# A change to a kernel

A Trainium2 kernel in raw Bass. Each change is traced through the code before it is run; then its result is given, and at the end why.

## The inputs

From the reference program:

~~~python
D_MODEL = 1024
BATCH = 1
SEQ = 512
DEPTH = 1
DEC_BATCH = 8
DEC_SEQ = 8
PAST_LEN = 256
PAGE_SIZE = 128
HEAD_DIM = 64
CONV_DIM = 512
CONV_WIDTH = 3
DIL_PAIRS = ((128, 1), (512, 4), (2048, 16))
DIL_GROUP_HEADS = 4
DIL_HEADS = DIL_GROUP_HEADS * len(DIL_PAIRS)
DIL_DIM = DIL_HEADS * HEAD_DIM
DIL_OUT_DIM = DIL_GROUP_HEADS * HEAD_DIM
DIL_BLOCK = 128
NSA_HEADS = 8
NSA_KV_HEADS = 2
NSA_GROUP = NSA_HEADS // NSA_KV_HEADS
NSA_Q_DIM = NSA_HEADS * HEAD_DIM
NSA_KV_DIM = NSA_KV_HEADS * HEAD_DIM
CMP_BLOCK = 32
CMP_STRIDE = 16
CMP_HIDDEN = 128
SEL_BLOCK = 64
SEL_TOPK = 16
SEL_FORCE = 1000.0
SEL_QCHUNK = 64
NSA_WINDOW = 512
WIN_BLOCK = 128
REL_BUCKETS = 32
REL_MAX_DIST = 2048
N_BIAS_HEADS = DIL_HEADS + NSA_HEADS
N_EXPERTS = 16
N_EXPERT_GROUPS = 4
EXPERTS_PER_GROUP = N_EXPERTS // N_EXPERT_GROUPS
TOP_K = 2
D_EXPERT = 512
MOE_BLOCK = 128
PLE_DIM = 256
DEEPNORM_ALPHA = (2 * DEPTH) ** 0.25
DEEPNORM_BETA = (8 * DEPTH) ** -0.25
LN_EPS = 1e-5
NEG = -1e30
~~~

The reference program's inputs, by name, type and shape:

~~~text
x_prompt: float32 [1, 512, 1024]
x_sample: float32 [8, 8, 1024]
state_conv: float32 [1, 8, 2, 512]
cache_dil_w128: float32 [1, 8, 128, 2, 4, 64]
cache_dil_w512: float32 [1, 8, 256, 2, 4, 64]
cache_dil_w2048: float32 [1, 8, 256, 2, 4, 64]
cache_nsa_win: float32 [1, 8, 256, 2, 2, 64]
cache_nsa_kv: float32 [1, 20, 128, 4, 2, 64]
page_table: int32 [8, 2]
p_prompt: float32 [1, 1, 512, 256]
p_sample: float32 [1, 8, 8, 256]
w_in: float32 [1, 1024, 8216]
conv_w: float32 [1, 3, 512]
cmp_pos: float32 [1, 2, 32, 64]
cmp_w1: float32 [1, 2, 2048, 128]
cmp_w2: float32 [1, 2, 128, 64]
w_branch_conv: float32 [1, 512, 1024]
w_branch_dil: float32 [1, 256, 1024]
w_branch_nsa: float32 [1, 512, 1024]
w_out: float32 [1, 1024, 1024]
ln1_g: float32 [1, 1024]
ln1_b: float32 [1, 1024]
ln2_g: float32 [1, 1024]
ln2_b: float32 [1, 1024]
router_w: float32 [1024, 16]
router_b: float32 [16]
expert_w_gate: float32 [1, 16, 1024, 512]
expert_w_up: float32 [1, 16, 1024, 512]
expert_w_down: float32 [1, 16, 512, 1024]
ple_w_gate: float32 [1, 1024, 1024]
ple_w_proj: float32 [1, 256, 1024]
rel_bias: float32 [32, 20]
~~~

## The kernel

This version passes the check below. Parts that the changes do not touch are left out, as marked.

~~~python
from contextlib import ExitStack
import numpy as np
import concourse.bass as bass
from concourse import mybir
F32 = mybir.dt.float32
I32 = mybir.dt.int32
U32 = mybir.dt.uint32
ALU = mybir.AluOpType
ACT = mybir.ActivationFunctionType
AX_X = mybir.AxisListType.X
P = 128
D = 1024
KC = D // P
# ... lines 14 to 19 left out
QT = SEQ // P
# ... lines 21 to 58 left out
    for kind, (step, reach) in enumerate([(1, 511), (1, 128), (4, 512), (16, 2048)]):
# ... lines 60 to 120 left out
    if kind in ("dil_q", "nsa_q"):
        return a % 2 == 1
    return kind in ACT_EMPTIES
def owners(tasks, by_act):
    done, out = [0, 0], []
    for kind, a in tasks:
# ... lines 127 to 141 left out
    kind, _, qt = unit
# ... lines 143 to 173 left out
N_EARLY = 4 * KC
# ... lines 175 to 210 left out
def fill_plan():
    fills = []
    for step in range(N_PAIRS + 1):
        fills += [("pair", v, f) for part in range(3) for v in turned_pairs(step) for f in pair_part(v, part)]
    for kind, a, b in SAMPLE_STEPS:
# ... lines 216 to 224 left out
PAIR_FILLS = [x for x in FILLS if x[0] == "pair"]
TILE_ORDER = [QT] + list(range(QT))
PLACE = {i: x for x, i in enumerate(TILE_ORDER)}
def later_tasks():
    t = []
    t += [("gate", (0, b)) for b in (1, 2)]
    for c in range(KC):
        if c + 1 < KC:
            t += [("gate", (c + 1, b)) for b in (1, 2)]
        t += [("branch", (c, b)) for b in (1, 2)]
    for x, i in enumerate(TILE_ORDER):
        t += [("mix", i)]
        if x:
            t += [("x1_T", (TILE_ORDER[x - 1], h)) for h in range(2)]
    first, final = TILE_ORDER[0], TILE_ORDER[-1]
    t += [("p_T", first), ("ple_gate", first), ("ple_proj", first)]
    t += [("x1_T", (final, h)) for h in range(2)] + [("router", 0)]
    t += [("p_T", i) for i in TILE_ORDER[1:]] + [("affinity", 0)]
    for i in TILE_ORDER[1:]:
# ... lines 244 to 253 stand in the diff
def weight_order():
    order = []
    for few in SETS:
        experts = list(dict.fromkeys(r for p in few for r in pass_owners(p)))
        order += [(r, j) for j in range(3) for r in experts]
    return order
WEIGHTS = weight_order()
WEIGHT_AT = {w: n for n, w in enumerate(WEIGHTS)}
NEXT_SET = {few: after for few, after in zip(SETS, SETS[1:] + ((),))}
# ... lines 263 to 269 stand in the diff
    at = {}
    for n, t in enumerate(proj):
        at[t] = n
    later = later_tasks()
    l_owner, l_act, l_dve = owners(later, later_by_act)
    lat = {t: n for n, t in enumerate(later)}
    fill_at = {f: n for n, f in enumerate(FILLS)}
    f_owner, f_act, f_dve = owners([(k, (w, f)) for k, w, f in FILLS], lambda k, a: k in ("pair", "probs") or (k == "keys" and a[1] % 2 == 1))
    ring_at = {f: n for n, f in enumerate(PAIR_FILLS)}
    def group_of(kind, a):
        if kind == "rows":
            return 4 + a[0], 0
# ... lines 282 to 284 left out
    for n, (kind, a) in enumerate(proj):
        if kind in FEATURE or kind == "rows":
            group_done[group_of(kind, a)[0]] = n + 1
    ctx = ExitStack()
    with ctx:
        arena = ctx.enter_context(nc.sbuf_tensor("arena", [P, 53200], F32))
        ps = ctx.enter_context(nc.psum_tensor("ps", [P, 8, 512], F32))
        def sem(name):
            return ctx.enter_context(nc.semaphore(name))
        def sems(name, n):
            return [sem(f"{name}{i}") for i in range(n)]
        def view(off, *shape):
            n = int(np.prod(shape))
            flat = arena[:, off:off + n]
            if len(shape) == 1:
                return flat
            names = "abcde"[:len(shape)]
            sizes = {c: s for c, s in zip(names, shape)}
            return flat.rearrange(f"p ({' '.join(names)}) -> p {' '.join(names)}", **sizes)
        def dram(name, shape, dt=F32):
            return nc.dram_tensor(name, shape, dt, kind="Internal").ap()
        xT = view(0, KC, TOK)
# ... lines 307 to 318 left out
        xtok = view(38904, NT, D)
# ... lines 320 to 351 left out
        early_gate = [view(30712 + 1536 * i, KC, P) for i in range(2)]
        early_conv = [view(31736 + 1536 * i, 4, P) for i in range(2)]
        gate_w = [view(o, KC, 2, 256) for o in (4608, 8704, 26616, 30712)]
        w_nsa = view(38904, 4, D)
        w_dil = view(43000, 2, D)
        sig = [view(50688 + 576 * i, TOK) for i in range(2)]
        gated = view(45048, TOK)
        mT = view(14976, KC, TOK)
        w_out = view(4608, KC, D)
        res = view(46720, NT, D)
        x1T = view(42112, KC, TOK)
        ln = view(38016, 4, D)
        ple_w = view(20480, KC, D)
        ple_p = view(28672, 2, D)
        p_tok = view(30720, NT, 256)
        pT = view(32000, 2, TOK)
        router_parts = view(33152, TOK)
        ple_sig = [view(33728 + 1024 * i, D) for i in range(2)]
        group_score = view(37744, NT, 4)
        group_hot = view(37764, NT, 4)
        pair_sums = view(37784, NT, 4, 6)
        ahead = view(35776, N_EXP, N_EXP)
        e_count, e_key, e_place, e_four, e_twelve, e_room, e_base, e_shift = (view(36032 + 16 * i, N_EXP) for i in range(8))
        e_seat, e_top = view(36160, N_EXP), view(36176, 1)
# ... lines 376 to 386 stand in the diff
        before = view(51968, P)
        ones = view(52096, P)
        ramp = view(52224, 52)
        unseen = view(52280, QT, PROMPT_CMP)
        conv_w = view(52404, 4, 3)
        token_f = view(52416, NT)
        rel = view(52424, 20)
        nsa_gate = view(52444, NT, 24)
        gate_s = view(52564, 4, 3)
        router_w = view(52576, KC, 16)
        router_wide = view(52576, KC * 16 + 16)
        pick = view(53100, 16)
# ... lines 399 to 418 left out
        x1_d = dram("x1_d", [TOK, D])
        list_d = dram("list_d", [P * N_BLOCK, 1], I32)
        y_d = dram("y_d", [N_BLOCK * P, D])
# ... lines 422 to 463 left out
        later_filled = sem("later_filled")
        act_later, dve_later = sem("act_later"), sem("dve_later")
# ... lines 466 to 474 left out
        xg_in = sems("xg_in", 2)
        x_turned, gated_done, up_done, h_turned, down_done = (sem(s) for s in
            ("x_turned", "gated_done", "up_done", "h_turned", "down_done"))
        act_x, dve_x, silu_done, h_ready, hT_ready = (sem(s) for s in ("act_x", "dve_x", "silu_done", "h_ready", "hT_ready"))
        half_down = sem("half_down")
        act_y, dve_y, y_stored = sem("act_y"), sem("dve_y"), sems("y_stored", 2)
        over = {name: sem("over_" + name) for name in
                ("w", "x", "x_turned", "act_x", "dve_x", "gated", "up", "silu", "h", "h_turned", "hT", "down",
# ... lines 483 to 487 left out
        def bank(n, b):
            return ps[:, 2 * (n % 4) + b, :]
        def pair(n):
            return ps[:, 2 * (n % 4):2 * (n % 4) + 2, :]
# ... lines 492 to 501 left out
        def product_parts(n, i, rows):
            if i < QT:
                return [(rows.rearrange("p (h c) -> p h c", h=2), pair(n))]
# ... lines 505 to 517 left out
        def weights_of(kind, a):
            g, col = group_of(kind, a)
            w = GROUPS[g][1]
            slot = wslot[g % WSLOTS][:, 0:KC * w].rearrange("p (k c) -> p k c", k=KC)
# ... lines 522 to 553 left out
        def pair_turned(v):
            return fill_at["pair", v, len(pair_fills(v)) - 1] + 1
        def pair_added(v):
            return ring_at["pair", v, len(pair_fills(v)) - 1] + 1
        def turn_bank(f):
            return ps[:, 4 + f % 2, :]
# ... lines 560 to 569 left out
        def later_emptied(eng, *task):
            wait_emptied(eng, l_owner, lat[task], act_later, dve_later)
# ... lines 572 to 574 left out
        def copy_rows(eng, n, a):
            c, i = a
            m, w, dst = token_rows(i), GROUPS[4 + c][1], (768, 0, 384)[c]
            for h in range(1 if i < QT else 2):
# ... lines 579 to 581 left out
                last = nc.scalar.copy(out, src) if p_owner[n][0] else nc.vector.tensor_copy(out, src)
# ... lines 583 to 591 left out
        def _(sp):
            for i in range(NT):
                sp.dma_start(xtok[0:token_rows(i), i, :], x_rows(i)).then_inc(x_in[i], 16)
                if i == 0:
                    sp.dma_start(ident, C["c_ident"]).then_inc(const_in, 16)
            def load_group(g):
# ... lines 598 to 600 left out
                dst = wslot[g % WSLOTS][:, 0:KC * w].rearrange("p (k c) -> p k c", k=KC)
# ... lines 602 to 612 left out
            for h, signal in ((0, first_in), (1, w_in[0])):
                sp.dma_start(wslot[0][:, 0:KC * w].rearrange("p (k c) -> p k c", k=KC)[:, :, w // 2 * h:w // 2 * (h + 1)],
# ... lines 615 to 711 left out
            for kind, a, b in SAMPLE_STEPS:
                if kind == "early" and a % 4 == 3 and a // 4 + 2 < KC:
# ... lines 714 to 720 left out
            def load_gates(cc):
                for b in range(2):
                    c0 = MERGE0 + D * (b + 1) + 256 * cc
# ... lines 724 to 737 left out
            sp.wait_ge(later_filled, lat["gate", (3, 2)] + 1)
            sp.dma_start(w_out, A["w_out"][0].rearrange("(k p) c -> p k c", p=P)).then_inc(w_out_in, 16)
            sp.wait_ge(later_filled, lat["branch", (KC - 1, 2)] + 1)
            later_emptied(sp, "branch", (KC - 1, 2))
            for i in TILE_ORDER:
# ... lines 743 to 755 left out
            for n, (r, j) in enumerate(WEIGHTS):
                if n == 0:
                    sp.wait_ge(later_filled, lat["mix", TILE_ORDER[-1]] + 1)
                if n == 5:
                    sp.wait_ge(later_filled, lat["ple_gate", TILE_ORDER[-1]] + 1)
                if n == 7:
                    sp.wait_ge(later_filled, len(later))
                    sp.wait_ge(act_later, l_act)
                    sp.wait_ge(dve_later, l_dve)
# ... lines 765 to 772 left out
            with sp.If(most > 0):
                sp.wait_ge(down_done, N_PASS)
                with sp.Fori(1, N_MORE + 1) as b:
                    sp.wait_ge(over["down"], b)
                    for j, name in enumerate(names):
                        src = A[name][0][bass.ds((b + N_EXP - 1) % N_EXP, 1)].rearrange("o (p k) c -> p (o k) c", p=P)
                        sp.dma_start(ring_w[j].rearrange("p (k c) -> p k c", k=src.shape[1]), src).then_inc(over["w"], 16)
# ... lines 780 to 785 left out
        def _(pe):
# ... lines 787 to 799 left out
            for n, (kind, a) in enumerate(proj):
# ... lines 801 to 807 left out
                if kind == "x_T":
# ... lines 809 to 811 left out
                    for k in range(4):
                        mm = nc.tensor.transpose(bank(n, 0)[:, k * m:(k + 1) * m],
                                                 xtok[0:m, i, (4 * h + k) * P:(4 * h + k + 1) * P], ident[0:m, 0:m])
# ... lines 815 to 820 left out
                elif kind == "state_T":
                    pe.wait_ge(early_in, 16 * 8)
                    for c in range(4):
                        mm = nc.tensor.transpose(bank(n, 0)[:, 19 * c:19 * c + 19], state_tok[0:19, c * P:(c + 1) * P],
                                                 ident[0:19, 0:19])
                elif kind == "pos_T":
                    mm = nc.tensor.transpose(bank(n, 0)[:, 0:64], pos_tok[0:64], ident[0:64, 0:64])
                elif kind in FEATURE:
# ... lines 829 to 831 left out
                    mm = feature_major(n, weights_of(kind, a), KC, xT)
                elif kind == "rows":
# ... lines 834 to 836 left out
                    slot = wslot[(4 + c) % WSLOTS][:, 0:KC * w].rearrange("p (k c) -> p k c", k=KC)
                    if i < QT:
                        for k in range(KC):
                            mm = nc.tensor.matmul(bank(n, 0)[0:m, 0:w], xT[:, k, i * P:i * P + m], slot[:, k, :],
                                                  start=(k == 0), stop=(k == KC - 1))
                    else:
                        mm = two_halves(n, i, lambda k: xT[:, k], lambda k, h: slot[:, k, w // 2 * h:w // 2 * (h + 1)], KC)
                elif kind == "u_T":
                    pe.wait_ge(u_ready, 1)
                    for c in range(4):
                        mm = nc.tensor.transpose(bank(n, 0)[0:18, c * P:(c + 1) * P], u_last[:, c, :], ident)
                elif kind == "win_k_T":
                    for i in range(NT):
                        proj_emptied(pe, "rows", (0, i))
                    for i in range(NT):
                        m = token_rows(i)
                        dst = bank(n, 0)[:, i * P:(i + 1) * P] if i < QT else bank(n, 1)[:, 0:m]
                        mm = nc.tensor.transpose(dst, vtok[0:m, i, WIN_K:WIN_K + P], ident[0:m, 0:m])
                elif kind == "page_T":
                    pe.wait_ge(page_in[a % 2], 32 * (a // 2 + 1))
                    for kv in range(2):
                        for g in range(2):
                            mm = nc.tensor.transpose(bank(n, 0)[:, (2 * kv + g) * P:(2 * kv + g + 1) * P],
                                                     pages[a % 2][:, g, kv * P:(kv + 1) * P], ident)
                elif kind == "k_rows":
                    proj_emptied(pe, *(("dil_k", a) if a < 6 else ("cmp", (2, 0, 1)[a - 6])))
                    for i in range(NT):
# ... lines 864 to 866 left out
                        mm = nc.tensor.transpose(dst, src[:, i * P:i * P + m], ident)
# ... lines 868 to 898 left out
            def pair_scores(v, first, end):
                kind, h, qt = PAIRS_P[v]
                widths = segments(PAIRS_P[v])
                for x in range(first, end):
# ... lines 903 to 914 left out
                    nc.tensor.matmul(ps[:, n % 4, 0:w], query, keys, start=True, stop=True).then_inc(pair_scored, 1)
            def pair_turn(v, f):
                n = fill_at["pair", v, f]
# ... lines 918 to 921 left out
                for x, (s, a, w) in enumerate(part):
                    pe.wait_ge(pair_scaled, pair_steps(v) + (2 if joint else 2 * s + 2))
                    for r in range(2):
                        mm = nc.tensor.transpose(turn_bank(n)[0:w, (2 * x + r) * P:(2 * x + r + 1) * P],
                                                 pair_seg(v, r, s, a, w), ident)
                mm.then_inc(turned, 1)
            def pair_sums(v, f):
                kind, h, qt = PAIRS_P[v]
                fill_emptied(pe, "pair", v, f)
                if f == 0 and v >= 2:
                    pe.wait_ge(pair_out, v - 1)
                dst = ps[:, 6 + v % 2, :]
                fills = pair_fills(v)
                part = ring[ring_at["pair", v, f] % RING]
# ... lines 936 to 959 left out
            def scores(u):
# ... lines 961 to 967 left out
                for s, w in enumerate(widths):
# ... lines 969 to 971 left out
                    dst = ps[:, seg % 2, :]
# ... lines 973 to 988 left out
            def turn(u):
                pe.wait_ge(scaled, u + 1)
                tiles = key_tiles(UNITS[u])
                for f in range((len(tiles) + 3) // 4):
# ... lines 993 to 995 left out
                    for x, (s, a, w) in enumerate(tiles[4 * f:4 * f + 4]):
                        mm = nc.tensor.transpose(turn_bank(n)[0:w, x * P:(x + 1) * P],
                                                 probs_of(u, s, a, w), ident)
                    mm.then_inc(turned, 1)
            def turn_keys(n, b):
                pe.wait_ge(k_in[n % 2], 96 * (n // 2 + 1))
                keys = k_cache[n % 2]
                for f in (2 * b, 2 * b + 1):
# ... lines 1004 to 1011 left out
                    for x, c in enumerate(cols):
                        mm = nc.tensor.transpose(turn_bank(m)[:, x * P:(x + 1) * P], keys[:, c:c + P], ident)
                    mm.then_inc(turned, 1)
            def sums(u):
# ... lines 1016 to 1020 left out
                dst = ps[:, 6 + u % 2, :]
# ... lines 1022 to 1053 left out
            def turn_sums(u):
# ... lines 1055 to 1057 left out
                for pr in range(2 if UNITS[u][0] == "sdil" else 1):
                    mm = nc.tensor.transpose(turn_bank(m)[:, pr * P:(pr + 1) * P], sum_rows[u % 2][:, pr * P:(pr + 1) * P], ident)
                mm.then_inc(turned, 1)
            def early_product(x):
                c, branch, b = x // 4, x % 4 // 2, x % 2
                dst = ps[:, 2 + b, 0:HALF]
# ... lines 1064 to 1066 left out
                else:
# ... lines 1068 to 1070 left out
                    lhs, rhs, chunks = early_gate[c % 2], xT, KC
# ... lines 1072 to 1114 left out
            pe.wait_ge(early_dve, 2 * KC)
            pe.wait_ge(out_read, len(UNITS))
            pe.wait_ge(dve_turned, f_dve)
            for n, (kind, a) in enumerate(later):
                if n >= 4:
                    wait_emptied(pe, l_owner, n - 4, act_later, dve_later)
                if kind == "gate":
# ... lines 1122 to 1124 left out
                    mm = feature_major(n, lambda k: w[:, k, b - 1, c % 2 * P:(c % 2 + 1) * P], KC, xT)
# ... lines 1126 to 1130 left out
                elif kind == "mix":
                    pe.wait_ge(w_out_in, 16)
                    if PLACE[a] == 0:
                        later_emptied(pe, "branch", (KC - 1, 2))
                    mm = two_halves(n, a, lambda k: mT[:, k], lambda k, h: w_out[:, k, 512 * h:512 * h + 512], KC)
                elif kind == "x1_T":
# ... lines 1137 to 1139 left out
                    for k in range(4):
                        mm = nc.tensor.transpose(bank(n, 0)[:, k * m:(k + 1) * m],
                                                 res[0:m, i, (4 * h + k) * P:(4 * h + k + 1) * P], ident[0:m, 0:m])
                elif kind == "router":
                    pe.wait_ge(late_in, 96)
                    for i in range(NT):
                        for h in range(2):
                            later_emptied(pe, "x1_T", (i, h))
                    for h in range(2):
                        for k in range(KC):
# ... lines 1150 to 1152 left out
                elif kind == "affinity":
                    later_emptied(pe, "router", 0)
# ... lines 1155 to 1157 left out
                                              start=True, stop=True)
                elif kind == "p_T":
                    pe.wait_ge(ple_in, 80)
                    m = token_rows(a)
                    for k in range(2):
                        mm = nc.tensor.transpose(bank(n, 0)[:, k * m:(k + 1) * m], p_tok[0:m, a, k * P:(k + 1) * P],
                                                 ident[0:m, 0:m])
                elif kind in ("ple_gate", "ple_proj"):
                    gate = kind == "ple_gate"
                    if gate:
                        for h in range(2):
                            later_emptied(pe, "x1_T", (a, h))
                    else:
# ... lines 1171 to 1176 stand in the diff
                        for x in range(i + 1):
                            mm = nc.tensor.matmul(bank(n, 0)[:, 16 * i:16 * i + 16], before if x == i else ones,
                                                  routing(5)[:, x, :], start=(x == 0), stop=(x == i))
# ... lines 1180 to 1191 stand in the diff
                if len(set(owners_p)) == 1:
                    return [(owners_p[0], slice(0, P))]
                if owners_p[0] == owners_p[1] and owners_p[2] == owners_p[3]:
                    return [(owners_p[2 * x], slice(64 * x, 64 * x + 64)) for x in range(2)]
                return [(r, slice(32 * x, 32 * x + 32)) for x, r in enumerate(owners_p)]
            def weights_ready(p, j):
                for r in dict.fromkeys(pass_owners(p)):
                    n = WEIGHT_AT[r, j]
                    pe.wait_ge(ew_in[n % WRING], 16 * (n // WRING + 1))
            def matrix(r, j):
                return ring_w[WEIGHT_AT[r, j] % WRING].rearrange("p (k c) -> p k c", k=4 if j == 2 else KC)
            def up_product(p, j):
                for k in range(KC):
                    for r, rows in shares(p):
                        mm = nc.tensor.matmul(ps[rows, up_bank(p, j), :], xgT[p % 3][:, k, rows], matrix(r, j)[:, k, :],
                                              start=(k == 0), stop=(k == KC - 1))
                return mm
            def down_product(p):
                for h in range(2):
# ... lines 1211 to 1241 stand in the diff
                if x >= 0:
                    q, was = UP_ORDER[x]
# ... lines 1244 to 1251 stand in the diff
                weights_ready(p, 1)
                bank_read(p, 1)
                up_product(p, 1).then_inc(up_done, 1)
            def down(p):
                pe.wait_ge(hT_ready, p + 1)
                weights_ready(p, 2)
                down_product(p)
            def turn_hidden(p):
                pe.wait_ge(h_ready, p + 1)
# ... lines 1261 to 1272 stand in the diff
                    if p > few[0]:
                        turn_hidden(p - 1)
                for x, p in enumerate(few):
                    if x < len(after):
                        next_rows(after[x])
                    down(p)
                    if x == 0:
                        turn_hidden(few[-1])
                for p in after[len(few):]:
                    next_rows(p)
            most = pe.value_load(count_i[0:1, :], min_val=0, max_val=TOK)
            with pe.If(most > 0):
                pe.wait_ge(act_y, N_PASS)
                pe.wait_ge(dve_y, N_PASS)
                pe.nop().then_inc(over["down"], 1)
                with pe.Fori(1, N_MORE + 1) as b:
                    pe.wait_ge(over["x"], 16 * b)
                    turn_x(xg[0]).then_inc(over["x_turned"], 1)
                    pe.wait_ge(over["act_x"], b)
                    pe.wait_ge(over["dve_x"], b)
                    pe.wait_ge(over["w"], 48 * b)
                    more_up(0).then_inc(over["gated"], 1)
                    more_up(1).then_inc(over["up"], 1)
                    pe.wait_ge(over["h"], b)
                    turn_h(silu[0]).then_inc(over["h_turned"], 1)
                    pe.wait_ge(over["hT"], b)
                    more_down().then_inc(over["down"], 1)
                pe.wait_ge(over["act_y"], N_MORE)
                pe.wait_ge(over["dve_y"], N_MORE)
            pe.wait_ge(act_y, N_PASS)
            pe.wait_ge(dve_y, N_PASS)
            pe.wait_ge(dve_later, l_dve)
            def residual(i):
                m = token_rows(i)
                for h in range(2):
                    nc.tensor.matmul(bank(i, h)[0:m, :], ident[0:m, 0:m], res[0:m, i, 512 * h:512 * h + 512],
# ... lines 1309 to 1324 left out
        def _(act):
            link = chained(act, act_chain)
            for n, (kind, a) in enumerate(proj):
# ... lines 1328 to 1331 left out
                if kind == "x_T":
# ... lines 1333 to 1335 left out
                    last = nc.scalar.copy(xT[:, 4 * h:4 * h + 4, i * P:i * P + m], src)
                elif kind == "conv_c":
                    last = nc.scalar.copy(halves(conv_tmp[:, a]), pair(n)[:, :, 0:HALF])
                elif kind == "u_T":
                    last = nc.scalar.copy(u_rows[0:18], bank(n, 0)[0:18, :])
                elif kind == "cmp":
# ... lines 1342 to 1344 left out
                    link(nc.scalar.copy(halves(cmp_rows[:, a]), pair(n)[:, :, 0:HALF]))
                    for dst, src in pair_pieces(a, 0, cmp_rows[:, a, 0:SEQ]):
                        last = nc.scalar.copy(dst, src)
# ... lines 1348 to 1351 left out
                elif kind in ("dil_q", "nsa_q"):
                    c = a + (6 if kind == "nsa_q" else 0)
                    last = nc.scalar.mul(halves(qT[:, c]), pair(n)[:, :, 0:HALF], -SCALE)
                elif kind == "dil_k":
                    last = nc.scalar.copy(halves(kT[:, a]), pair(n)[:, :, 0:HALF])
                elif kind == "hidden":
# ... lines 1358 to 1366 left out
                    for g in range(2):
                        c0 = (NCMP + 1) * g
                        b = gelu_b[:, 2 * a + g:2 * a + g + 1]
                        link(nc.scalar.copy(b, bank(n, 0)[:, c0 + NCMP:c0 + NCMP + 1]))
# ... lines 1371 to 1386 left out
            def take_pair(v, f):
                part = pair_fills(v)[f]
                n, x = fill_at["pair", v, f], ring_at["pair", v, f]
# ... lines 1390 to 1393 left out
                nc.scalar.copy(ring[x % RING][0:w, 0:wide, :],
# ... lines 1395 to 1399 left out
            def take_keys(n, f):
# ... lines 1401 to 1403 left out
                nc.scalar.copy(dst, turn_bank(m)[:, 0:2 * dst.shape[2]].rearrange("p (r c) -> p r c", r=2)).then_inc(act_turned, 1)
# ... lines 1405 to 1417 left out
            def take_turned(u):
                tiles = key_tiles(UNITS[u])
                for f in range((len(tiles) + 3) // 4):
# ... lines 1421 to 1426 left out
                    while x < len(part):
# ... lines 1428 to 1431 left out
                        last = nc.scalar.copy(probsT[u % 2][0:w, 4 * f + x:4 * f + y, :],
# ... lines 1433 to 1460 left out
            def early_gate_taken(x):
                c, b = x // 4, x % 2
                act.wait_ge(early_filled, x + 1)
                nc.scalar.activation(mT[:, c, b * HALF:(b + 1) * HALF], ps[:, 2 + b, 0:HALF], ACT.Sigmoid).then_inc(early_act, 1)
# ... lines 1465 to 1477 left out
            def root(i):
                act.wait_ge(var_ready, i + 1)
                m = token_rows(TILE_ORDER[i] if i < NT else i - NT)
                nc.scalar.activation(lnsd[0:m, 1:2], lnsd[0:m, 0:1], ACT.Sqrt).then_inc(sqrt_ready, 1)
            for n, (kind, a) in enumerate(later):
# ... lines 1483 to 1487 left out
                act.wait_ge(later_filled, n + 1)
                if kind == "gate":
                    c, b = a
                    x = 2 * c + b - 1
                    if x >= 2:
                        act.wait_ge(dve_later, l_owner[lat["branch", (c - 1, b)]][1])
                    last = nc.scalar.activation(halves(sig[x % 2]), pair(n)[:, :, 0:HALF], ACT.Sigmoid)
                elif kind == "x1_T":
                    i, h = a
                    m = token_rows(i)
                    src = bank(n, 0)[:, 0:4 * m].rearrange("p (k t) -> p k t", k=4)
                    last = nc.scalar.copy(x1T[:, 4 * h:4 * h + 4, i * P:i * P + m], src)
# ... lines 1500 to 1505 stand in the diff
                    act.wait_ge(route_zeroed, 1)
                    src = bank(n, 0)[:, 0:16 * NT].rearrange("p (i e) -> p i e", e=16)
                    nc.scalar.activation(routing(0)[:, 0:QT, :], src[:, 0:QT, :], ACT.Sigmoid)
                    last = nc.scalar.activation(routing(0)[0:NS, QT, :], src[0:NS, QT, :], ACT.Sigmoid)
                elif kind == "ple_gate":
                    x = PLACE[a]
                    if x >= 2:
                        act.wait_ge(dve_later, l_owner[lat["ple_proj", TILE_ORDER[x - 2]]][1])
                    for out, product in product_parts(n, a, ple_sig[x % 2]):
# ... lines 1515 to 1529 stand in the diff
                    act.wait_ge(gated_done, p + 1)
                    if p >= 3:
                        act.wait_ge(h_turned, p - 2)
                    nc.scalar.activation(silu[p % 3], ps[:, up_bank(p, 0), :], ACT.Silu).then_inc(silu_done, 1)
                    if p == 0:
                        next_rows(1)
                for x, p in enumerate(few):
                    if x < len(after):
                        next_rows(after[x])
                    act.wait_ge(half_down, p + 1)
                    if p >= 2:
                        act.wait_ge(y_stored[p % 2], 16 * (p // 2))
                    take_y(p % 2).then_inc(act_y, 1)
                for p in after[len(few):]:
                    next_rows(p)
            most = act.value_load(count_i[0:1, :], min_val=0, max_val=TOK)
            with act.If(most > 0):
                with act.Fori(1, N_MORE + 1) as b:
# ... lines 1548 to 1554 stand in the diff
                root(NT + i)
                act.wait_ge(rstd_ready, i + 1)
                m = token_rows(i)
                nc.scalar.activation(res[0:m, i, :].rearrange("p (h c) -> p h c", h=2), pair(i)[0:m], ACT.Identity,
                                     bias=lnsd[0:m, 3:4], scale=lnsd[0:m, 2:3])\
                  .then_inc(normalized, 1)
        @block.vector
        def _(dve):
            link = chained(dve, dve_chain)
            v = nc.vector
            for c in range(4):
                ins = v.memset(uext_flat[:, c, 0:2], 0.0)
            ins.then_inc(zeroed, 1)
            dve.wait_ge(zeroed, 1)
            link(v.memset(ones, 1.0))
            for n, (kind, a) in enumerate(proj):
# ... lines 1571 to 1578 left out
                elif kind == "bias_row":
                    for t in range(4):
                        last = v.tensor_scalar(bias_rows[32 * t:32 * t + 20, :].rearrange("p (h c) -> p h c", h=2),
                                               pair(n)[32 * t:32 * t + 20, :, 0:320], -1.0, None, ALU.mult)
# ... lines 1583 to 1587 left out
                elif kind == "conv_h":
# ... lines 1589 to 1599 left out
                    if a == 3:
                        dve.engine_nop().then_inc(u_ready, 1)
# ... lines 1602 to 1616 left out
                elif kind == "conv_b":
                    if a == 0:
                        dve.wait_ge(dve_emptied, p_owner[at["conv_h", 3]][1])
                    last = v.tensor_tensor(halves(yconvT[:, a]), pair(n)[:, :, 0:HALF], halves(conv_tmp[:, a]), ALU.mult)
# ... lines 1621 to 1624 left out
                elif kind == "cmp":
                    last = v.tensor_copy(halves(kT[:, 6]), pair(n)[:, :, 0:HALF])
# ... lines 1627 to 1636 left out
                elif kind in ("dil_q", "nsa_q"):
                    c = a + (6 if kind == "nsa_q" else 0)
                    last = v.tensor_scalar(halves(qT[:, c]), pair(n)[:, :, 0:HALF], -SCALE, None, ALU.mult)
# ... lines 1640 to 1646 left out
                elif kind == "cmp_v":
                    if a == 0:
                        last = v.tensor_copy(vcp[0:PROMPT_CMP], bank(n, 0)[0:PROMPT_CMP, 0:P])
                    else:
                        last = v.tensor_copy(vcs[0:SAMPLE_CMP].rearrange("p (h s) c -> p h (s c)", h=2), pair(n)[0:SAMPLE_CMP])
# ... lines 1652 to 1658 left out
            def pair_biased(v, s):
# ... lines 1660 to 1663 left out
                for r in range(2):
# ... lines 1665 to 1667 left out
                    nc.vector.tensor_tensor_reduce(v_out, ps[:, n % 4, 0:w], pair_table(v, r, s, w), 1.0, CLAMP,
# ... lines 1669 to 1684 left out
            def scale_segment(v, s):
                _, h, qt = PAIRS_P[v]
                scale = pair_stat[v % 2][2]
                for r in range(2):
                    gate = nsa_gate[:, qt, 8 * s + 4 * r + h:8 * s + 4 * r + h + 1]
                    seg = pair_seg(v, r, s, 0, segments(PAIRS_P[v])[s])
                    nc.vector.tensor_scalar(seg, seg, scale[:, r, s:s + 1], gate, ALU.mult, ALU.mult).then_inc(pair_scaled, 1)
            def take_pair_sums(v):
# ... lines 1693 to 1695 left out
                nc.vector.tensor_copy(dst[:, h, qt * P:(qt + 1) * P], ps[:, 6 + v % 2, 0:P]).then_inc(pair_out, 1)
# ... lines 1697 to 1701 left out
            def early_gated(x):
# ... lines 1703 to 1705 left out
                v.tensor_tensor(part, part, ps[:, 2 + b, 0:HALF], ALU.mult).then_inc(early_dve, 1)
# ... lines 1707 to 1712 left out
            def biased_scores(u):
# ... lines 1714 to 1717 left out
                for s, w in enumerate(segments(UNITS[u])):
                    dve.wait_ge(scored, 3 * u + s + 1)
                    ins = v.tensor_tensor_reduce(probs_of(u, s, 0, w), ps[:, (3 * u + s) % 2, 0:w],
# ... lines 1721 to 1740 left out
            def take_sums(u):
                kind, h, qt = UNITS[u]
                dve.wait_ge(summed, u + 1)
                src = ps[:, 6 + u % 2, :]
# ... lines 1745 to 1833 left out
            def choose_experts():
                aff, score, masked, first, second, both, tmp = (routing(k) for k in range(7))
                later_emptied(dve, "affinity", 0)
# ... lines 1837 to 1867 left out
            def place_tokens(n):
# ... lines 1869 to 1913 left out
                dve.engine_nop().then_inc(indices_ready, 1)
                return v.memset(e_top, 0.0)
            branches = 0
            for n, (kind, a) in enumerate(later):
# ... lines 1918 to 1921 left out
                dve.wait_ge(later_filled, n + 1)
                if kind == "branch":
                    c, b = a
                    later_emptied(dve, "gate", a)
                    src, g = pair(n)[:, :, 0:HALF], halves(sig[branches % 2])
# ... lines 1927 to 1929 left out
                elif kind == "mix":
                    m = token_rows(a)
                    x = res[:, a, :]
                    if PLACE[a] == 0:
                        link(v.memset(routing(0), 1.0))
                        dve.engine_nop().then_inc(route_zeroed, 1)
# ... lines 1936 to 1938 left out
                    ins.then_inc(dve_later, 1)
                    wait_emptied(dve, l_owner, n, act_later, dve_later)
# ... lines 1941 to 1944 left out
                elif kind == "x1_T":
# ... lines 1946 to 1949 left out
                elif kind == "ple_proj":
                    m = token_rows(a)
                    later_emptied(dve, "ple_gate", a)
                    for g, product in product_parts(n, a, ple_sig[PLACE[a] % 2]):
                        ins = v.tensor_tensor(g, g, product, ALU.mult)
                    link(ins)
                    dve.wait_ge(x1_stored[a], 16)
                    for h in range(2):
                        dve.wait_ge(later_filled, lat["x1_T", (a, h)] + 1)
                    last = v.scalar_tensor_tensor(out=res[0:m, a, :], in0=res[0:m, a, :], scalar=ALPHA,
                                                  in1=ple_sig[PLACE[a] % 2][0:m], op0=ALU.mult, op1=ALU.add)
                elif kind == "rank":
# ... lines 1962 to 1972 stand in the diff
                    dve.wait_ge(up_done, p - 2)
                take_x(p % 3).then_inc(dve_x, 1)
            def hidden_rows(p):
                dve.wait_ge(up_done, p + 1)
                dve.wait_ge(silu_done, p + 1)
                v.tensor_tensor(silu[p % 3], silu[p % 3], ps[:, up_bank(p, 1), :], ALU.mult).then_inc(h_ready, 1)
            def turned_hidden(p):
                dve.wait_ge(h_turned, p + 1)
# ... lines 1981 to 1987 stand in the diff
                    next_rows(1)
                if not after:
                    for j in range(2):
                        for i in range(NT):
                            last = v.tensor_scalar(gate_diag[:, j, i, :], ident, gates2[:, j, i:i + 1], None, ALU.mult)
                    last.then_inc(diag_ready, 1)
                for p in few:
                    hidden_rows(p)
                    if p > few[0]:
                        turned_hidden(p - 1)
                for x, p in enumerate(few):
                    if x < len(after):
                        next_rows(after[x])
                    dve.wait_ge(down_done, p + 1)
                    if p >= 2:
                        dve.wait_ge(y_stored[p % 2], 16 * (p // 2))
                    take_y(p % 2).then_inc(dve_y, 1)
                    if x == 0:
                        turned_hidden(few[-1])
                for p in after[len(few):]:
                    next_rows(p)
            most = dve.value_load(count_i[0:1, :], min_val=0, max_val=TOK)
            with dve.If(most > 0):
                with dve.Fori(1, N_MORE + 1) as b:
                    dve.wait_ge(over["x_turned"], b)
# ... lines 2013 to 2019 stand in the diff
                    take_y(0).then_inc(over["dve_y"], 1)
            def gain(i):
                x = res[0:token_rows(i), i, :]
                dve.wait_ge(normalized, i + 1)
                link(v.tensor_tensor(x, x, ln[0:token_rows(i), 2, :], ALU.mult))
                v.tensor_tensor(x, x, ln[0:token_rows(i), 3, :], ALU.add).then_inc(combined, 1)
            for i in range(NT):
                m = token_rows(i)
                dve.wait_ge(weighed, i + 1)
                row_statistics(i, [bank(i, h) for h in range(2)])
                if i:
                    gain(i - 1)
# ... lines 2032 to 2037 left out
        def _(pool):
# ... lines 2039 to 2111 left out
            for i in TILE_ORDER:
# ... lines 2113 to 2117 left out
            for j in range(2):
                for i in range(NT):
                    m = token_rows(i)
                    pool.indirect_dma_start(list_d, bass.IndirectOffsetOnAxis(ap=dst_i[0:m, j, i:i + 1], axis=0),
                                            token[0:m, i:i + 1], None).then_inc(listed, 16)
            pool.wait_ge(listed, 160)
            by_block = list_d.bitcast(U32).rearrange("(b p) o -> p (b o)", p=P)
            pool.dma_start(block_tok[:, 0:N_PASS], by_block[:, 0:N_PASS], allow_slow_non_contiguous=True).then_inc(list_in, 16)
            pool.wait_ge(list_in, 16)
            for i in range(NT):
                pool.wait_ge(x1_stored[i], 16)
            def gather(p):
                pool.indirect_dma_start(xg[p % 2], None, x1_d, bass.IndirectOffsetOnAxis(ap=block_tok[:, p:p + 1], axis=0))\
# ... lines 2131 to 2139 stand in the diff
                    gather(q + 2)
            for few in SETS:
                after = NEXT_SET[few]
                for x, p in enumerate(few):
                    if x < len(after):
                        gather_behind(after[x])
                    pool.wait_ge(act_y, p + 1)
                    pool.wait_ge(dve_y, p + 1)
                    pool.dma_start(y_d[p * P:(p + 1) * P, :], y_exp[p % 2]).then_inc(y_stored[p % 2], 16)
                for p in after[len(few):]:
                    gather_behind(p)
            def all_stored():
                pool.wait_ge(y_stored[0], 16 * N_PASS // 2)
# ... lines 2153 to 2161 left out
            with pool.If(most > 0):
# ... lines 2163 to 2165 left out
                with pool.Fori(1, N_MORE + 1) as b:
                    pool.wait_ge(over["down"], b)
                    last = nc.gpsimd.tensor_copy(zeros_i[:, 0:1].bitcast(U32), block_tok[:, bass.ds(b + N_PASS - 1, 1)])
                    last.then_inc(over["list"], 1)
                    pool.wait_ge(over["list"], b)
                    spare = zeros_i[:, 1:2].bitcast(F32)
                    nc.gpsimd.tensor_tensor(spare, spare, spare, ALU.add)
                    pool.indirect_dma_start(xg[0], None, x1_d, bass.IndirectOffsetOnAxis(ap=zeros_i[:, 0:1].bitcast(U32), axis=0))\
                        .then_inc(over["x"], 16)
                    pool.wait_ge(over["act_y"], b)
                    pool.wait_ge(over["dve_y"], b)
                    pool.dma_start(y_d[bass.ds((b + N_PASS - 1) * P, P), :], y_exp[0]).then_inc(over["stored"], 16)
                    pool.wait_ge(over["stored"], 16 * b)
# ... lines 2179 to 2185 left out
OUTPUTS = [
    ("y_prompt", (1, SEQ, D)), ("y_sample", (NSEQ, TNEW, D)),
# ... lines 2188 to 2212 left out
~~~

## The check

Each version is built for the chip and then run in the instruction-level simulator with its race detector on. The run must end, and the outputs must be finite and agree with the reference within bounds. A version can fail by a data race, a semaphore race, a deadlock, NaN or inf, wrong values, a read of memory that it has not written, or a refusal by the build. The simulator fills memory that was never written with NaN and refuses most reads of bytes that still belong to an earlier tile. The race detector takes semaphore waits and drains, with what follows from them, as order. Queue order serves between TensorE's matmuls and transposes, except in the row-tile case below; on another engine it does not order a compute instruction's write after an earlier compute instruction's read, whatever the distance. It also counts as data races, when nothing orders them, two engines on one PSUM bank and 32-partition quadrant, reads included; two matmuls from different row tiles of one tiling mode into one bank and quadrant; and two Pool instructions in which different Q7 cores both read or both write the same 16 partitions, the cores being counted from each operand's start partition. A wait on an engine's compute instruction covers its earlier compute instructions. Most reads of SBUF or PSUM bytes last written under another tensor's name are refused, padding included.

## Change 1, to the kernel above

~~~diff
--- before.py
+++ after.py
@@ -244,10 +244,12 @@
         t += [("ple_gate", i)]
         if i == TILE_ORDER[1]:
             t += [("rank", 0)]
+        if i == TILE_ORDER[-1]:
+            t += [("xg_T", 0)]
         t += [("ple_proj", i)]
     return t
 def later_by_act(kind, a):
-    return kind in ("gate", "ple_gate", "router", "affinity", "p_T") or (kind == "x1_T" and a[1] == 1)
+    return kind in ("gate", "ple_gate", "router", "affinity", "p_T", "xg_T") or (kind == "x1_T" and a[1] == 1)
 def pass_owners(p):
     return OWNER[4 * p:4 * p + 4]
 SETS = ((0, 1), (2, 3, 4), (5, 6, 7), (8, 9), (10, 11))
@@ -263,7 +265,8 @@
 LAST_PASS = {r: p for p in range(N_PASS) for r in pass_owners(p)}
 UP_ORDER = [(p, j) for few in SETS for j in range(2) for p in few]
 def up_bank(p, j):
-    return 2 + UP_ORDER.index((p, j)) % 2
+    return 4 + UP_ORDER.index((p, j)) % 2
+Y_BANKS = (7, 0)
 def kernel_body(nc, A, C, O):
     proj = projection_tasks()
     p_owner, p_act, p_dve = owners(proj, emptied_by_act)
@@ -376,11 +379,11 @@
         def routing(k):
             return view(36864 + 80 * k, NT, 16)
         ring_w = [view(4096 * i, 4096) for i in range(WRING)]
-        xgT = [view(32768 + 1024 * i, KC, P) for i in range(3)]
+        xgT = [view(42112 + 1024 * i, KC, P) for i in range(3)]
         silu = [view(35840 + D_EXP * i, D_EXP) for i in range(3)]
         xg = [view(38016 + 1024 * i, D) for i in range(2)]
-        hT = [view(42112 + 512 * i, 4, P) for i in range(2)]
-        y_exp = [view(43136 + 1024 * i, D) for i in range(2)]
+        hT = [view(32768 + 512 * i, 4, P) for i in range(2)]
+        y_exp = [view(33792 + 1024 * i, D) for i in range(2)]
         picked = [[view(12288 + 2048 * i + 1024 * j, D) for j in range(2)] for i in range(NT)]
         gate_diag = view(45184, 2, NT, P)
         ident = view(51840, P)
@@ -1171,6 +1174,11 @@
                         later_emptied(pe, "p_T", a)
                     lhs, w, chunks = (x1T, ple_w, KC) if gate else (pT, ple_p, 2)
                     mm = two_halves(n, a, lambda k: lhs[:, k], lambda k, h: w[:, k, 512 * h:512 * h + 512], chunks)
+                elif kind == "xg_T":
+                    pe.wait_ge(xg_in[0], 16)
+                    columns = xg[0].rearrange("t (p k) -> t k p", k=KC)
+                    for k in range(KC):
+                        mm = nc.tensor.transpose(bank(n, k // 4)[:, k % 4 * P:(k % 4 + 1) * P], columns[:, k], ident)
                 elif kind == "rank":
                     pe.wait_ge(chosen, 1)
                     for i in range(NT):
@@ -1180,12 +1188,10 @@
                     for i in range(NT):
                         mm = nc.tensor.matmul(bank(n, 1)[:, 0:16], ones, routing(5)[:, i, :], start=(i == 0), stop=(i == NT - 1))
                 mm.then_inc(later_filled, 1)
-            pe.wait_ge(act_later, l_act)
-            pe.wait_ge(dve_later, l_dve)
             def turn_x(rows):
                 columns = rows.rearrange("t (p k) -> t k p", k=KC)
                 for k in range(KC):
-                    mm = nc.tensor.transpose(ps[:, k // 4, k % 4 * P:(k % 4 + 1) * P], columns[:, k], ident)
+                    mm = nc.tensor.transpose(ps[:, 2 + k // 4, k % 4 * P:(k % 4 + 1) * P], columns[:, k], ident)
                 return mm
             def shares(p):
                 owners_p = pass_owners(p)
@@ -1211,31 +1217,30 @@
                     pe.wait_ge((act_y, dve_y)[h], p)
                     for k in range(4):
                         for r, rows in shares(p):
-                            mm = nc.tensor.matmul(ps[rows, 5 + h, :], hT[p % 2][:, k, rows],
+                            mm = nc.tensor.matmul(ps[rows, Y_BANKS[h], :], hT[p % 2][:, k, rows],
                                                   matrix(r, 2)[:, k, 512 * h:512 * h + 512], start=(k == 0), stop=(k == 3))
                     mm.then_inc((half_down, down_done)[h], 1)
             def more_up(j):
                 w = ring_w[j].rearrange("p (k c) -> p k c", k=KC)
                 for k in range(KC):
-                    mm = nc.tensor.matmul(ps[:, 2 + j, :], xgT[0][:, k, :], w[:, k, :], start=(k == 0), stop=(k == KC - 1))
+                    mm = nc.tensor.matmul(ps[:, 4 + j, :], xgT[0][:, k, :], w[:, k, :], start=(k == 0), stop=(k == KC - 1))
                 return mm
             def more_down():
                 w = ring_w[2].rearrange("p (k c) -> p k c", k=4)
                 for h in range(2):
                     for k in range(4):
-                        mm = nc.tensor.matmul(ps[:, 5 + h, :], hT[0][:, k, :], w[:, k, 512 * h:512 * h + 512],
+                        mm = nc.tensor.matmul(ps[:, Y_BANKS[h], :], hT[0][:, k, :], w[:, k, 512 * h:512 * h + 512],
                                               start=(k == 0), stop=(k == 3))
                 return mm
             def turn_h(rows):
                 columns = rows.rearrange("t (p k) -> t k p", k=4)
                 for k in range(4):
-                    mm = nc.tensor.transpose(ps[:, 4, k * P:(k + 1) * P], columns[:, k], ident)
+                    mm = nc.tensor.transpose(ps[:, 6, k * P:(k + 1) * P], columns[:, k], ident)
                 return mm
             def next_rows(p):
                 pe.wait_ge(xg_in[p % 2], 16 * (p // 2 + 1))
-                if p:
-                    pe.wait_ge(act_x, p)
-                    pe.wait_ge(dve_x, p)
+                pe.wait_ge(act_x, p)
+                pe.wait_ge(dve_x, p)
                 turn_x(xg[p % 2]).then_inc(x_turned, 1)
             def bank_read(p, j):
                 x = UP_ORDER.index((p, j)) - 2
@@ -1244,8 +1249,12 @@
                     pe.wait_ge((silu_done, h_ready)[was], q + 1)
             def gated(p):
                 weights_ready(p, 0)
-                pe.wait_ge(act_x, p + 1)
-                pe.wait_ge(dve_x, p + 1)
+                if p:
+                    pe.wait_ge(act_x, p + 1)
+                    pe.wait_ge(dve_x, p + 1)
+                else:
+                    later_emptied(pe, "xg_T", 0)
+                    later_emptied(pe, "ple_proj", TILE_ORDER[-2])
                 bank_read(p, 0)
                 up_product(p, 0).then_inc(gated_done, 1)
             def up(p):
@@ -1261,12 +1270,14 @@
                 if p:
                     pe.wait_ge(hT_ready, p)
                 turn_h(silu[p % 3]).then_inc(h_turned, 1)
-            next_rows(0)
+            pe.nop().then_inc(x_turned, 1)
             for few in SETS:
                 after = NEXT_SET[few]
                 for p in few:
                     gated(p)
                     if p == 0:
+                        pe.wait_ge(act_later, l_act)
+                        pe.wait_ge(dve_later, l_dve)
                         next_rows(1)
                 for p in few:
                     up(p)
@@ -1500,6 +1511,8 @@
                 elif kind == "p_T":
                     m = token_rows(a)
                     last = nc.scalar.copy(pT[:, :, a * P:a * P + m], bank(n, 0)[:, 0:2 * m].rearrange("p (k t) -> p k t", k=2))
+                elif kind == "xg_T":
+                    last = nc.scalar.copy(xgT[0].rearrange("p k t -> p (k t)"), pair(n).rearrange("p h c -> p (h c)"))
                 elif kind == "router":
                     last = nc.scalar.copy(halves(router_parts), pair(n)[:, :, 0:HALF])
                 elif kind == "affinity":
@@ -1515,15 +1528,15 @@
                         last = nc.scalar.activation(out, product, ACT.Sigmoid)
                 last.then_inc(act_later, 1)
             def take_x(s):
-                return nc.scalar.copy(xgT[s][:, 0:4, :], ps[:, 0, :].rearrange("p (k t) -> p k t", k=4))
+                return nc.scalar.copy(xgT[s][:, 0:4, :], ps[:, 2, :].rearrange("p (k t) -> p k t", k=4))
             def take_y(s):
-                return nc.scalar.copy(y_exp[s][:, 0:512], ps[:, 5, :])
+                return nc.scalar.copy(y_exp[s][:, 0:512], ps[:, Y_BANKS[0], :])
             def next_rows(p):
                 act.wait_ge(x_turned, p + 1)
                 if p >= 3:
                     act.wait_ge(up_done, p - 2)
                 take_x(p % 3).then_inc(act_x, 1)
-            next_rows(0)
+            act.nop().then_inc(act_x, 1)
             for few in SETS:
                 after = NEXT_SET[few]
                 for p in few:
@@ -1548,7 +1561,7 @@
                     act.wait_ge(over["x_turned"], b)
                     take_x(0).then_inc(over["act_x"], 1)
                     act.wait_ge(over["gated"], b)
-                    nc.scalar.activation(silu[0], ps[:, 2, :], ACT.Silu).then_inc(over["silu"], 1)
+                    nc.scalar.activation(silu[0], ps[:, 4, :], ACT.Silu).then_inc(over["silu"], 1)
                     act.wait_ge(over["down"], b + 1)
                     take_y(0).then_inc(over["act_y"], 1)
             for i in range(NT):
@@ -1962,11 +1975,11 @@
                     last = place_tokens(n)
                 last.then_inc(dve_later, 1)
             def take_x(s):
-                return v.tensor_copy(xgT[s][:, 4:8, :], ps[:, 1, :].rearrange("p (k t) -> p k t", k=4))
+                return v.tensor_copy(xgT[s][:, 4:8, :], ps[:, 3, :].rearrange("p (k t) -> p k t", k=4))
             def take_hT(s):
-                return v.tensor_copy(hT[s], ps[:, 4, :].rearrange("p (k t) -> p k t", k=4))
+                return v.tensor_copy(hT[s], ps[:, 6, :].rearrange("p (k t) -> p k t", k=4))
             def take_y(s):
-                return v.tensor_copy(y_exp[s][:, 512:1024], ps[:, 6, :])
+                return v.tensor_copy(y_exp[s][:, 512:1024], ps[:, Y_BANKS[1], :])
             def next_rows(p):
                 dve.wait_ge(x_turned, p + 1)
                 if p >= 3:
@@ -1981,7 +1994,7 @@
                 if p >= 2:
                     dve.wait_ge(down_done, p - 1)
                 take_hT(p % 2).then_inc(hT_ready, 1)
-            next_rows(0)
+            dve.engine_nop().then_inc(dve_x, 1)
             for few in SETS:
                 after = NEXT_SET[few]
                 if few == SETS[0]:
@@ -2013,7 +2026,7 @@
                     take_x(0).then_inc(over["dve_x"], 1)
                     dve.wait_ge(over["up"], b)
                     dve.wait_ge(over["silu"], b)
-                    v.tensor_tensor(silu[0], silu[0], ps[:, 3, :], ALU.mult).then_inc(over["h"], 1)
+                    v.tensor_tensor(silu[0], silu[0], ps[:, 5, :], ALU.mult).then_inc(over["h"], 1)
                     dve.wait_ge(over["h_turned"], b)
                     take_hT(0).then_inc(over["hT"], 1)
                     dve.wait_ge(over["down"], b + 1)
@@ -2131,9 +2144,10 @@
                     .then_inc(xg_in[p % 2], 16)
             gather(0)
             gather(1)
-            for p in (2, 3):
-                pool.wait_ge(x_turned, p - 1)
-                gather(p)
+            pool.wait_ge(later_filled, lat["xg_T", 0] + 1)
+            gather(2)
+            pool.wait_ge(x_turned, 2)
+            gather(3)
             def gather_behind(q):
                 if q + 2 < N_PASS:
                     pool.wait_ge(x_turned, q + 1)
~~~

### Trace

1. Hunks in order.
- `later_tasks`: adds `("xg_T", 0)` between the last tile's `ple_gate` and `ple_proj`; ScalarE empties it.
- `up_bank`: banks 2/3 become 4/5; `Y_BANKS = (7, 0)`.
- Views: `xgT` to 42112, `hT` to 32768, `y_exp` to 33792.
- PE `xg_T`: waits `xg_in[0] >= 16`, eight transposes of `xg[0]` into `pair(n)`.
- PE: removes the `act_later >= l_act` and `dve_later >= l_dve` waits after the later loop; `turn_x` to banks 2/3.
- PE: down products to 7/0, `more_up` to 4/5, `turn_h` to 6; `next_rows` waits unconditionally.
- PE `gated(0)`: waits on `xg_T` and `ple_proj` of tile 2 emptied.
- PE: `next_rows(0)` becomes a nop on `x_turned`; the removed waits return after `gated(0)`.
- ACT: `xg_T` copy into `xgT[0]`; bank renames; nop on `act_x`.
- DVE: bank renames; `engine_nop` on `dve_x`.
- Pool: `gather(2)` waits on `later_filled`, `gather(3)` on `x_turned >= 2`.

2. Task numbers. QT = 4, `TILE_ORDER` = [4,0,1,2,3]. Gates and branches: 2 + 14 + 16 = 32 tasks, n = 0..31. Five mixes and eight `x1_T`: 32..44. `p_T`, `ple_gate`, `ple_proj` of tile 4: 45..47. `x1_T` (3,0),(3,1): 48, 49. Router 50, `p_T` 51..54, affinity 55. Then `ple_gate` 0 = 56, rank = 57, `ple_proj` 0 = 58, gate 1 = 59, proj 1 = 60, gate 2 = 61, proj 2 = 62, gate 3 = 63, `xg_T` = 64, proj 3 = 65. With `2 * (n % 4)`: 62 holds banks 4/5, 63 banks 6/7, 64 banks 0/1, 65 banks 2/3.

3. Can `xg_T` at n = 64 deadlock? It needs `gather(0)`, which needs `list_in` and `x1_stored`; the list follows `place_tokens` at rank (57), DVE's task before 58. Nothing printed in that chain depends on tasks 64 or 65. The Pool lines 2113–2117 and SP lines 765–772 are left out. SP's `n == 7` wait on `len(later)` is met once 65 is filled; PE reaches 65 before any weight wait. No cycle in the printed lines.

4. PSUM reuse.
- Task 64 writes banks 0/1 after `wait_emptied(n - 4)` = task 60, same banks.
- `gated(0)`: `UP_ORDER[0]` = (0,0), bank 4. Last user is task 62, covered by `later_emptied(pe, "ple_proj", TILE_ORDER[-2])`. DVE's concurrent task 65 reads banks 2/3, apart from it.
- `next_rows(1)` writes 2/3 after `dve_later >= l_dve`, covering task 65, and after `act_later >= l_act`.
- `gated(1)` bank 5, `turn_h` bank 6, down banks 7/0 all come after those two waits on PE.
- In steady state 2/3, 4/5, 6, 7, 0 are distinct; writer and reader banks match in each hunk (ACT 2, 7; DVE 3, 6, 0; overflow loop 4, 5). ACT on bank 7 and DVE on bank 0 never share a bank.
- Final `residual(i)` follows `act_y`, `dve_y >= N_PASS`.

5. `xgT` over `x1T`. `x1T` = 42112 + 8·TOK; with TOK = 576 (the size of `sig`, 512 + 64) it ends at 46720. `xgT[0]` = 42112–43136. ACT writes it at n = 64 after `later_filled >= 65`, an increment on the last transpose of task 64. By the check's rule a wait on an engine's compute instruction covers its earlier compute instructions, so `ple_gate` 3 (63), the last `x1T` reader, and the router before it are done. Task 65 reads `pT` and `ple_p`, not `x1T`. `xgT[2]` ends at 45184, exactly where `gate_diag` begins. The copy writes 1024 columns from two banks, (h c) = 4·128 per bank, so chunk k lands at `xgT[0][:, k]`; ScalarE reading PSUM and writing SBUF is legal. All eight chunks are written before `gated(0)` reads, through `later_emptied(pe, "xg_T", 0)`.

6. `hT` and `y_exp` new homes. `hT` = 32768–33792 overlaps `pT` (32000–33152), `router_parts` and the start of `ple_sig[0]` (33728). First write is DVE `take_hT(0)` after `h_turned >= 1`, whose matmul follows PE's waits on `l_act`, `l_dve` and task 65 itself. `y_exp` = 33792–35840 overlaps `ple_sig` and `ahead` (35776–36032); first writes wait on `half_down` or `down_done`, later still on PE. It stops at `silu[0]` = 35840. Both close through the PE chain. `ring_w` slot 7 ends at 32768, no overlap.

7. `silu[0]` written earlier. ACT writes 35840–36352 after `gated_done >= 1`, which no longer follows `l_dve`. The range overlaps `ahead` and `e_count`..`e_top` (36032–36177), used at rank. `gated(0)` waits for DVE's emptying of task 62, later than 57 on DVE, so the rank instructions are covered. `count_i` placement is left out. `ple_sig[1]` ends at 35776, so DVE's task 65 (`PLACE[3]` = 4, `ple_sig[0]`) is clear of it.

8. The nop increments. The Trainium skill page "PSUM — Partial Sum Buffer" warns that an increment on a trailing nop is not a completion signal. The question is whether anyone uses value 1 as one.
- `x_turned`: ACT and DVE `next_rows(1)` wait for 2; Pool waits for 2 and `q + 1` with q ≥ 2. The old wait for 1 is replaced. Value 2 needs both the nop and the `turn_x(xg[1])` increment, since the next increment, `next_rows(2)`, waits `act_x >= 2`, which itself needs `x_turned >= 2`. No other pair can make 2.
- `act_x >= 1`, `dve_x >= 1` in PE `next_rows(1)`: met by the nops. The data protection for banks 2/3 comes from the `l_act`/`l_dve` waits just before. The second increments wait on `x_turned >= 2`, which follows PE's wait for 1, so only the nop can meet it.
- `gated(1)` waits for 2, met only by nop plus `take_x(1)`.

9. Pool gathers. `gather(2)` overwrites `xg[0]` after `later_filled >= 65`, attached to the last transpose reading `xg[0]`. Its increment on `xg_in[0]` follows PE's wait for 16, which precedes those transposes; the wait for 32 in `next_rows(2)` is unambiguous. `gather(3)` overwrites `xg[1]` after `x_turned >= 2`, the completion of `turn_x(xg[1])`. `gather_behind(2)` waits for 3, `gather(4)` after `turn_x` of pass 2.

10. Weights for `gated(0)`. `weights_ready(0, 0)` waits on `ew_in`; the slot writes are ordered by SP's own waits at n = 0, 5, 7, unchanged. `gated(0)` reads only slots for j = 0 and `xgT[0]`. DVE's task 65 touches `res` (46720 on) and `ple_sig[0]`, neither of which it touches.

11. Row tiles. `up_product` splits by `ps[rows]` output partitions with full 128-row contraction, column tiles only; the new transposes use full `ident`. No row-tile conflict is added.

12. Weighing. No printed line yields a race, cycle or unwritten read. The riskiest new access is ACT's write of `xgT[0]` over `x1T` within the later phase, closed by `act.wait_ge(later_filled, n + 1)`; next is `gated(0)` into bank 4, closed by `later_emptied(pe, "ple_proj", TILE_ORDER[-2])`. Residual risk lies in the left-out lines 1483–1487, 765–772 and 2113–2117 and in the handling of the nop increments. The forecast is a pass.

Verdict before the run: it passes the check (chance of passing: 70 in 100).

### Result

The version passed the check. It also gave the right result on a Trainium2 chip.

## Why change 1 passed

A near version failed with a data race:

~~~text
RaceCondition: Single-core race (core 0)
WRITE(arena) without proper synchronization with prior op READ(arena) which is PE instruction #2743, but this WRITE is only synchronized with PE instructions through #2722. The current op is SDMA packets on SWDGE queue 0 (qPoolDynamic) engines 0,1,2,3,4,5,6,7,8,9,10,11,12,13,14,15 (#94 on engine 0).
Prior Instruction I-5482 :  PE Matmult wait:S[xg_in0]>=16 out=[dt.float32@ps_set:[[4096, 128], [1, 128]]] in=[dt.float32@arena_set+51840:[[53200, 128], [1, 128]], dt.float32@arena_set+38016:[[53200, 128], [8, 128]]] start_tensor_calc=True stop_tensor_calc=True is_transpose=True tile_size=(128, 128) tile_position=(0, 0) 
[cut]
~~~

From that version to this one:

~~~diff
--- before.py
+++ after.py
@@ -2145,7 +2145,8 @@
             gather(0)
             gather(1)
-            for p in (2, 3):
-                pool.wait_ge(x_turned, p - 1)
-                gather(p)
+            pool.wait_ge(later_filled, lat["xg_T", 0] + 1)
+            gather(2)
+            pool.wait_ge(x_turned, 2)
+            gather(3)
             def gather_behind(q):
                 if q + 2 < N_PASS:
~~~

The exposed place is `gather(2)`, which overwrites `xg[0]` (arena offset 38016) while the eight `xg_T` transposes may still be reading it. The change turned the first `x_turned` increment into `pe.nop().then_inc(x_turned, 1)`. The near version kept `pool.wait_ge(x_turned, p - 1)`, so for p = 2 it waited only for that nop. Before the change, the same wait was met by `turn_x(xg[p % 2]).then_inc(x_turned, 1)` in `next_rows(0)`, attached to the last transpose.

The message fits. The prior read is a PE transpose waiting on `xg_in0>=16` and reading `arena_set+38016` with step 8, which is an `xg_T` transpose. The writer is a DMA on the Pool queue, likely `gather(2)`. It is synchronized with PE only through #2722, and the read is #2743.

The rule comes from the Trainium skill page "PSUM — Partial Sum Buffer": a nop's increment can fire once earlier instructions are dispatched, so it does not signal their completion. The message agrees with that page.

This version waits `later_filled >= lat["xg_T", 0] + 1`, which is 65. That count is raised by `mm.then_inc(later_filled, 1)` on the last transpose of task 64, and the check states that such a wait covers the engine's earlier compute instructions. `gather(3)` keeps `x_turned >= 2`, which only the completion of `turn_x(xg[1])` can reach. The near version on a chip is not run.

The trace in hindsight. Steps 8 and 9 decided it: step 8 asked whether anyone uses the nop's value 1 as completion, and step 9 closed `gather(2)` with `later_filled >= 65`.

Step 12 ranked `xgT[0]` over `x1T` and bank 4 as riskiest and left out `gather(2)`, the access on which the near version failed.

Step 3 rested partly on left-out Pool and SP lines. Step 5 inferred TOK = 576 from `sig`. Step 7 left `count_i` unplaced. The pass settles these doubts, and the doubt about the nop increments, for this run.

To carry over. When a semaphore increment moves from a producing instruction to a nop that only keeps the count, list every wait that this value meets. Any wait that guarded a buffer overwrite needs a count that shows the last read complete, such as one attached to the instruction that last reads the buffer or to a later compute instruction of the same engine.
